# A change to a kernel

A Trainium2 kernel in raw Bass. Each change is traced through the code before it is run; then its result is given, and at the end why.

## The inputs

From the reference program:

~~~python
D_MODEL = 1024
BATCH = 1
SEQ = 1024
DEPTH = 1
DEC_BATCH = 8
DEC_SEQ = 16
PAST_LEN = 512
CHUNK = 64
Q_BLOCK = 128
MIX_DIM = D_MODEL
SSD_WIDTH = MIX_DIM // 2
SSD_HEADDIM = 64
SSD_HEADS = SSD_WIDTH // SSD_HEADDIM
SSD_GROUPS = 2
SSD_HPG = SSD_HEADS // SSD_GROUPS
SSD_STATE = 128
SSD_CONV = 4
SSD_CHUNK = CHUNK
SSD_CONV_DIM = SSD_WIDTH + 2 * SSD_GROUPS * SSD_STATE
DA_WIDTH = MIX_DIM - SSD_WIDTH
DA_DK = 64
DA_DV = 2 * DA_DK
DA_HEADS = DA_WIDTH // DA_DV
REL_BUCKETS = 32
REL_MAX_DIST = 128
D_FF = ((8 * D_MODEL // 3 + 127) // 128) * 128
FFN_CONV = 3
EPS = 1e-6
IN_DIM = SSD_WIDTH + SSD_CONV_DIM + SSD_HEADS + 3 * DA_WIDTH
SPLITS = [SSD_WIDTH,
          SSD_WIDTH + SSD_CONV_DIM,
          SSD_WIDTH + SSD_CONV_DIM + SSD_HEADS,
          SSD_WIDTH + SSD_CONV_DIM + SSD_HEADS + DA_WIDTH,
          SSD_WIDTH + SSD_CONV_DIM + SSD_HEADS + 2 * DA_WIDTH]
kernel_name = 'hybrid_ssd_diffattn_streaming_encoder_step'
~~~

The reference program's inputs, by name, type and shape:

~~~text
x_prompt: float32 [1, 1024, 1024]
x_sample: float32 [8, 16, 1024]
c_prompt: float32 [1, 1024]
c_sample: float32 [8, 1024]
cache_k: float32 [1, 8, 512, 4, 128]
cache_v: float32 [1, 8, 512, 4, 128]
state_ssm: float32 [1, 8, 8, 64, 128]
state_ssm_conv: float32 [1, 8, 3, 1024]
state_ffn_conv: float32 [1, 8, 2, 5632]
w_ada: float32 [1, 1024, 6144]
b_ada: float32 [1, 6144]
norm_mix_w: float32 [1, 1024]
w_in: float32 [1, 1024, 3080]
ssm_conv_w: float32 [1, 4, 1024]
ssm_conv_b: float32 [1, 1024]
ssm_dt_bias: float32 [1, 8]
ssm_a_log: float32 [1, 8]
ssm_d: float32 [1, 8]
ssm_norm_w: float32 [1, 512]
lambda_q1: float32 [1, 64]
lambda_k1: float32 [1, 64]
lambda_q2: float32 [1, 64]
lambda_k2: float32 [1, 64]
attn_subln_w: float32 [1, 128]
rel_bias: float32 [32, 4]
w_out: float32 [1, 1024, 1024]
norm_ffn_w: float32 [1, 1024]
w_up: float32 [1, 1024, 5632]
ffn_conv_w: float32 [1, 3, 5632]
ffn_conv_b: float32 [1, 5632]
w_down: float32 [1, 2816, 1024]
final_norm_w: float32 [1024]
~~~

## The kernel

This version passes the check below. Parts that the changes do not touch are left out, as marked.

~~~python
from contextlib import ExitStack
import numpy as np
import concourse.bass as bass
from concourse import mybir
F32 = mybir.dt.float32
F32R = mybir.dt.float32r
ALU = mybir.AluOpType
ACT = mybir.ActivationFunctionType
AX = mybir.AxisListType
P = 128
D = 1024
KT = D // P
SEQ, NB, TS, PAST = 1024, 8, 16, 512
T = SEQ + NB * TS
NT = T // P
# ... lines 16 to 20 left out
NCOND = 1 + NB
# ... lines 22 to 25 left out
TG = 384
NG = T // TG
XB_W = 3 + SEQ + NB * (TS + 3)
def constants():
# ... lines 30 to 41 left out
    c["future"] = np.where(i[None, :] // 64 > i[:, None] // 64, NEG, 0.0)
    hq = (i // 32) * TS + i % TS
    c["pick"] = hq[:, None] == np.arange(NH * TS)[None, :]
# ... lines 45 to 50 stand in the diff
    large = 8 + (np.log(np.maximum(n, 1).astype(np.float32) / np.float32(8)) / np.float32(np.log(16.0)) * np.float32(8)).astype(np.int32)
    bucket = np.where(rel > 0, 16, 0) + np.where(n < 8, n, np.minimum(large, 15))
    onehot = np.zeros((P, 384))
    onehot[bucket, np.arange(384)] = 1.0
    onehot[15] -= 1.0
    at, cols = 0, {}
    for k, v in c.items():
        cols[k] = (at, at + v.shape[1])
        at += v.shape[1]
    return np.concatenate([np.asarray(v, np.float32) for v in c.values()], 1), cols, onehot[0:32].astype(np.float32)
def build(nc, a, o):
# ... lines 62 to 67 left out
    gates_d = dram("gates_scratch", (2, NCOND, D))
    bias_d = dram("bias_scratch", (NH, 384))
    x2_d = dram("x2_scratch", (T, D))
# ... lines 71 to 73 left out
    def at(name, shape, off, dt=F32):
        n = int(np.prod(shape[1:])) * 4
        assert off + n <= top, (name, off + n - top)
        return nc.alloc_sbuf_tensor_at(name, shape, dt, offset=off)
    def keep(name, shape, dt=F32):
        off = cursor[0]
        cursor[0] = off + (int(np.prod(shape[1:])) * 4 + 31) // 32 * 32
        return at(name, shape, off, dt)
    class Region:
        def __init__(self, off, end):
            self.off, self.end = off, end
        def __call__(self, name, shape, dt=F32):
            off = self.off
            self.off = off + (int(np.prod(shape[1:])) * 4 + 31) // 32 * 32
            assert self.off <= self.end, (name, self.off - self.end)
            return at(name, shape, off, dt)
    CONST = keep("CONST", [P, NCONST])
    def C(name, rows=P, c0=0, c1=None):
        lo, hi = ccols[name]
        return CONST[0:rows, lo + c0:(hi if c1 is None else lo + c1)]
    WR = keep("weights_raw", [P, 3, D])
    WH = [keep(f"weights_hi{i}", [P, D], F32R) for i in range(3)]
    WL = [keep(f"weights_lo{i}", [P, D], F32R) for i in range(3)]
    xr_off = cursor[0]
    XR = keep("x_rows", [P, 2, D])
    VCOL = keep("vector_cols", [P, 21])
    BCOL = keep("b_ada_cols", [P, 48])
    SCOL = keep("mod_cols", [P, 4, KT, NCOND])
    AM = keep("scale_mix_cols", [P, KT, NCOND])
    AF = keep("scale_ffn_cols", [P, KT, NCOND])
# ... lines 104 to 119 left out
    R2 = R1 + 2 * KT * T * 4
    R3 = R2 + KT * T * 4
    R4 = R3 + 4 * T * 4
# ... lines 123 to 135 stand in the diff
    ONEHOT = r("bucket_of_distance", [32, 384])
    WA = [r(f"w_ada{i}", [P, KT, 512]) for i in range(3)]
    r = Region(R1, R2)
    HH = r("h_hi", [P, KT, T], F32R)
    HL = r("h_lo", [P, KT, T], F32R)
    XBC = at("xbc_T", [P, 8, T], R2)
    ZT = at("z_T", [P, 4, T], R3)
# ... lines 143 to 148 stand in the diff
    WDT = r("w_dt", [P, KT, HS])
# ... lines 150 to 155 stand in the diff
    second = Region(xr_off, xr_off + 8192)
    XD2 = [r("ssd_xdt_a", [P, 512]), second("ssd_xdt_b", [P, 512])]
    XDE2 = [r("ssd_xdt_end_a", [P, 512]), second("ssd_xdt_end_b", [P, 512])]
# ... lines 159 to 168 left out
    r = Region(R2, R3)
    QT = r("q_T", [P, NH, T])
    KTT = r("k_T", [P, NH, T])
    r = Region(R4, top)
    VTOK = r("v_rows", [P, NT, 512])
    tmpa_off = r.off
    TMPA = r("kv_tmp_a", [P, T])
    BIASP = at("bias_prompt", [P, NH, 256], tmpa_off)
    BIASS = at("bias_sample", [P, 144], tmpa_off + 4096)
    TMPB = at("kv_tmp_b", [P, T], xr_off)
    brev_off = tmpa_off + 4096 + 576
    BREV3 = at("bias_flipped_a", [P, 3, 256], brev_off)
    BREV1 = at("bias_flipped_b", [P, 256], xr_off + 4608)
    BREVS = at("bias_flipped_sample", [P, 144], xr_off + 4608 + 1024)
    r = Region(R1, R2)
    PR = r("probs", [P, 2, 2, D])
    attn_off = r.off
    ATT = r("attn", [P, 2, D])
    r = Region(r.off, R2)
    KC = r("k_cache", [P, 2, 4, 512])
    VC = [r("v_cache_a", [P, 4, 512]), at("v_cache_b", [P, 4, 512], R2)]
    OT = r("o_T", [P, NH, T])
    ATB = [r("attn_T_a", [P, D])]
    ATB.append(at("attn_T_b", [P, D], xr_off))
    KTS = at("k_cache_T", [P, 2, NH, 512], R1)
    r = Region(attn_off, attn_off + 8192)
# ... lines 195 to 198 left out
    r = Region(xr_off, xr_off + 8192)
    PX = r("probs_new", [P, NB, P])
    r = Region(xr_off + 4096, xr_off + 8192)
# ... lines 202 to 248 left out
    with ctx:
        PS = ctx.enter_context(nc.psum_tensor("PS", [P, 8, 512], F32))
        sems = {}
        def sem(name):
            if name not in sems:
                sems[name] = ctx.enter_context(nc.semaphore(name))
            return sems[name]
# ... lines 256 to 266 left out
        def phase_end(e, name):
            e.drain().then_inc(sem("phase_done"), 1)
            e.wait_ge(sem("phase_done"), 4 * (PHASES.index(name) + 1))
# ... lines 270 to 282 left out
        def cols_unit(w, c0):
            return w[0, :, c0:c0 + P].rearrange("(k p) n -> p k n", p=P)
# ... lines 285 to 288 left out
        for c0 in IN_COLS:
            units.append(cols_unit(a["w_in"], c0))
# ... lines 291 to 305 left out
        NU = len(units)
        UP0, DN0 = [0, 2 * FT * 2], [0, 2 * FT]
# ... lines 308 to 320 stand in the diff
                sp.dma_start(dst, src).then_inc(sem("setup_in"), 16)
            setup(CONST[:, :], const_dram[:, :])
            setup(CROW[0:1, :], a["c_prompt"])
            setup(CROW[1:NCOND, :], a["c_sample"])
            setup(VROW[0:8, :], a["norm_mix_w"].rearrange("o (k p) -> (o k) p", p=P))
            setup(VROW[8:16, :], a["norm_ffn_w"].rearrange("o (k p) -> (o k) p", p=P))
# ... lines 327 to 334 stand in the diff
            setup(RELB[:, :], a["rel_bias"])
            setup(ONEHOT[:, :], onehot_dram[:, :])
            setup(HB[:, 0, :], a["ssm_dt_bias"].to_broadcast([P, HS]))
            setup(HB[:, 1, :], a["ssm_a_log"].to_broadcast([P, HS]))
# ... lines 339 to 350 stand in the diff
                             else WR[:, n % 3, :], units[n]).then_inc(sem(f"w_raw{n % 3}"), 16)
        @block.tensor
        def _(pe):
            ident = C("ident")
            def turn(out, src, rows=P):
                return pe.transpose(out, src, C("ident", rows, 0, rows))
            pe.wait_ge(sem("setup_in"), 16 * N_SETUP)
            pe.wait_ge(sem("cond_silu"), 1)
            for k in range(KT):
                turn(PS[:, 0, k * NCOND:(k + 1) * NCOND], CROWS[:, k * P:(k + 1) * P], NCOND)
# ... lines 361 to 366 left out
              .then_inc(sem("setup_turned"), 1)
            def ada_sum(c):
# ... lines 369 to 383 stand in the diff
                for k in range(KT):
                    g = 32 * (k % 4)
                    mm = pe.matmul(PS[g:g + 32, 4 + c % 2, :], CT[:, k, :], WA[c % 3][:, k, :],
                                   start=(k < 4), stop=(k >= 4))
# ... lines 388 to 394 stand in the diff
                last = max([i for i in range(j) if banks[i] == banks[j]], default=None)
                if last is not None:
                    pe.wait_ge(sem("h_raw"), 2 * (n0 + last + 1))
                for half in range(2):
                    for k in range(4):
                        src = rows[:, j % 2, (4 * half + k) * P:(4 * half + k + 1) * P]
                        mm = turn(PS[:, banks[j] + half, k * P:(k + 1) * P], src)
                    mm.then_inc(sem("h_turned"), 1)
            def products(out, pairs, inc=None):
                n = len(pairs)
                for i, (wh, wl, xh, xl) in enumerate(pairs):
                    pe.matmul(out, wh, xh, start=(i == 0), stop=False)
# ... lines 407 to 421 stand in the diff
            for j in range(NT):
# ... lines 423 to 432 stand in the diff
                                HH[:, k, g * TG:(g + 1) * TG], HL[:, k, g * TG:(g + 1) * TG]) for k in range(KT)])
            mm.then_inc(sem("dt_raw"), 1)
# ... lines 435 to 445 left out
            for j in range(NT):
                up, af = (C("upto_p"), C("after_p")) if j < NPT else (C("upto_s"), C("after_s"))
                pe.matmul(PS[:, 7, j * 16:j * 16 + 8], up, DTA[:, j, :], start=True, stop=True)
                pe.matmul(PS[:, 7, j * 16 + 8:j * 16 + 16], af, DTA[:, j, :], start=True, stop=True)
            for pr in range(4):
                mm = pe.matmul(PS[:, 7, 144 + pr * NB:144 + (pr + 1) * NB], XD2[0][:, pr * P:(pr + 1) * P],
                               C("inblk"), start=True, stop=True)
            mm.then_inc(sem("sums"), 1)
            in_unit(11)
            def ssd_in(j):
# ... lines 456 to 461 left out
                else:
                    pe.wait_ge(sem("proj_out"), 36)
# ... lines 464 to 550 left out
            def kv_turn(i):
                src = KTT[:, i, :] if i < 4 else (TMPA if i % 2 == 0 else TMPB)[:, :]
                pe.wait_ge(sem("proj_out"), 3 * (16 + i + 1))
# ... lines 554 to 656 left out
            for i in range(NT):
# ... lines 658 to 660 left out
                pe.matmul(PS[:, i % 2, :], C("ones"), SQ[:, i % 2, :], start=True, stop=True).then_inc(sem("o_sum"), 1)
# ... lines 662 to 671 left out
            for g in range(3):
                for f in range(KT):
# ... lines 674 to 677 left out
                    else:
                        pe.wait_ge(sem("yo_lo"), ((f - 4) * T + (g + 1) * TG - 1) // 512 + 1)
                    for jj in range(3):
                        for half in range(2):
                            if f == 0 and g >= 1:
                                pe.wait_ge(sem("mix_out"), 6 * (g - 1) + 2 * jj + half + 1)
# ... lines 684 to 704 left out
            for grp in range(2):
# ... lines 706 to 727 left out
                for i in range(tiles // 3 * FT):
# ... lines 729 to 732 left out
                    for jj in range(3):
                        for half in range(2):
                            if f == 0 and gg >= 1:
                                pe.wait_ge(sem("down_out"), 6 * (gg - 1) + 2 * jj + half + 1)
                            lhs = slice(jj * P, (jj + 1) * P)
                            ws = slice(half * 512, (half + 1) * 512)
                            out = PS[:, 2 * jj + half, :]
# ... lines 740 to 743 left out
                            if f == FT - 1 and 2 * jj + half < 5:
                                mm.then_inc(sem("down_bank"), 1)
                    mm.then_inc(sem("down_used"), 1)
                    if grp == 0 and i in NORM_AT:
                        turn_tile(NT + 6, NORM_AT.index(i), N2[1], BANKS_3)
# ... lines 749 to 759 left out
        def _(ve):
            def ch(ins):
                step(ve, ins, "dve_step")
            def out(ins, name):
                step(ve, ins, name)
            ve.wait_ge(sem("setup_in"), 16 * N_SETUP)
            ch(ve.tensor_tensor(LQK[:, 0, :], LQK[:, 0, :], LQK[:, 1, :], ALU.mult))
            ch(ve.tensor_tensor(LQK[:, 2, :], LQK[:, 2, :], LQK[:, 3, :], ALU.mult))
            ch(ve.tensor_reduce(LAM[:, 0:1], LQK[:, 0, :], AX.X, ALU.add))
            ch(ve.tensor_reduce(LAM[:, 1:2], LQK[:, 2, :], AX.X, ALU.add))
            ve.wait_ge(sem("setup_turned"), 3)
            ch(ve.tensor_copy(VCOL[:, :], PS[:, 0, 80:101]))
            ch(ve.tensor_copy(BCOL[:, :], PS[:, 0, 104:152]))
            ch(ve.memset(CT[:, :, :], 0.0))
            out(ve.tensor_copy(CT[:, :, 0:NCOND], PS[:, 0, 0:72].rearrange("p (k c) -> p k c", k=KT)), "cond_T")
            ch(ve.tensor_copy(SSMC[:, :, :], PS[:, 1, 0:232].rearrange("p (k c) -> p k c", k=8)))
            out(ve.tensor_copy(BVEC[:, :], PS[0:NH, 2, 0:384]), "bias_vec")
# ... lines 777 to 805 stand in the diff
                    for half in range(2):
                        ve.wait_ge(sem("h_turned"), 2 * (n0 + jj) + half + 1)
                        if jj >= 2 and half == 0:
                            ve.wait_ge(sem("h_lo"), n0 + jj - 1)
                        j = tiles[jj]
                        src = PS[:, banks[jj] + half, :]
                        dst = raw[:, jj % 2, 4 * half:4 * half + 4, :]
                        k0 = 4 * half
                        if j < NPT:
                            for k in range(4):
                                ins = ve.tensor_scalar(dst[:, k, :], src[:, k * P:(k + 1) * P],
                                                       A[:, k0 + k, 0:1], SCOL[:, sh, k0 + k, 0:1], ALU.mult, ALU.add)
# ... lines 818 to 820 left out
                            out(ins, "h_raw")
                        else:
                            for k in range(4):
                                d3 = dst[:, k, :].rearrange("p (b t) -> p b t", b=NB)
                                s3 = src[:, k * P:(k + 1) * P].rearrange("p (b t) -> p b t", b=NB)
                                sc = A[:, k0 + k, 1:NCOND].unsqueeze(2).to_broadcast([P, NB, TS])
                                shf = SCOL[:, sh, k0 + k, 1:NCOND].unsqueeze(2).to_broadcast([P, NB, TS])
                                ch(ve.tensor_tensor(d3, s3, sc, ALU.mult))
                                ins = ve.tensor_tensor(d3, d3, shf, ALU.add)
                                if k < 3:
                                    ch(ins)
                            out(ins, "h_raw")
                first, end = {None: (0, len(tiles)), 0: (0, 3), 1: (3, len(tiles))}[part]
                for jj in range(first, end):
                    ve.wait_ge(sem("h_sd"), n0 + jj + 1)
                    ch(ve.reciprocal(STAT[:, 16 + jj:17 + jj], STAT[:, jj:jj + 1]))
                    out(ve.tensor_scalar(nbuf[:, jj % 2, :], XR[:, jj % 2, :], STAT[:, 16 + jj:17 + jj], None, ALU.mult),
                        "normed")
                    if jj >= 1:
# ... lines 840 to 847 stand in the diff
                X = XRAW[:, c % 2, :]
                smp = X[:, 3 + SEQ:XB_W].rearrange("p (b t) -> p b t", b=NB)
# ... lines 850 to 853 left out
                ve.wait_ge(sem("proj_out"), 3 * (c + 1))
# ... lines 855 to 858 left out
                for t in range(4):
# ... lines 860 to 864 left out
                    else:
                        ins = ve.scalar_tensor_tensor(out=A[:, 0:SEQ], in0=pi, scalar=w, in1=A[:, 0:SEQ],
                                                      op0=ALU.mult, op1=ALU.add)
                        mark(ins, "dve_step")
                        ins = ve.scalar_tensor_tensor(out=As, in0=si, scalar=w, in1=As, op0=ALU.mult, op1=ALU.add)
                        if t < 3:
                            ch(ins)
                        else:
# ... lines 873 to 878 stand in the diff
            ch(ve.tensor_tensor(DT[:, :, :], PS[:, 7, 0:NT * HS].rearrange("p (j h) -> p j h", j=NT),
                                HB[:, 0, :].unsqueeze(1).to_broadcast([P, NT, HS]), ALU.add))
# ... lines 881 to 884 left out
            ch(ve.scalar_tensor_tensor(out=DT[:, :, :], in0=DT[:, :, :], scalar=0.0, in1=DTT[:, 1, :, :],
                                       op0=ALU.max, op1=ALU.add))
            ch(ve.scalar_tensor_tensor(out=DTA[:, :, :], in0=DT[:, :, :], scalar=-1.0,
                                       in1=HB[:, 3, :].unsqueeze(1).to_broadcast([P, NT, HS]),
                                       op0=ALU.mult, op1=ALU.mult))
            out(ve.tensor_copy(XD2[0][:, :].rearrange("p (h n) -> p h n", h=HS),
                               DTA[:, NPT, :].unsqueeze(2).to_broadcast([P, HS, HP])), "dta")
            ch(ve.tensor_tensor(LAM[:, 2:3], LAM[:, 1:2], LAM[:, 0:1], ALU.subtract))
            ch(ve.tensor_scalar(LAM[:, 2:3], LAM[:, 2:3], -LAM0, None, ALU.add))
            ch(ve.scalar_tensor_tensor(out=LAM[:, 3:4], in0=C("map2"), scalar=LAM[:, 2:3], in1=C("map1"),
                                       op0=ALU.mult, op1=ALU.add))
# ... lines 896 to 901 stand in the diff
                return ap.rearrange("p (h n) -> p h n", n=n)
            def ssd_tile_in(j):
# ... lines 904 to 913 left out
                mark(ve.tensor_tensor(heads(XD[:, :]), xs, DT[:, j, :].unsqueeze(2).to_broadcast([P, HS, HP]), ALU.mult),
                     "xd")
                mark(ve.tensor_tensor(heads(YX[:, :]), xs, HB[:, 2, :].unsqueeze(2).to_broadcast([P, HS, HP]), ALU.mult),
# ... lines 917 to 920 left out
                for g in range(2):
                    ins = ve.tensor_tensor(s4[:, g, :, :], s4[:, g, :, :],
                                           CBM[:, g, :].unsqueeze(1).to_broadcast([P, 4, P]), ALU.mult)
                    mark(ins, "dve_step" if g == 0 else "ssd_m")
                again(ve, "ssd_read")
            def ssd_tile_out(j):
# ... lines 927 to 929 left out
                if j >= 1:
                    mark(ve.tensor_tensor(heads(Y2[:, :]), heads(PS[:, 6, :]),
                                          ESM[:, j * 16:j * 16 + 8].unsqueeze(2).to_broadcast([P, HS, HP]), ALU.mult),
                         "dve_step")
                if 1 <= j < NPT:
                    ve.wait_ge(sem("cd_exp"), j + 1)
                    mark(ve.tensor_tensor(heads(HT[:, :]), heads(HT[:, :]),
                                          CD[:, j % 2, :].unsqueeze(2).to_broadcast([P, HS, HP]), ALU.mult), "dve_step")
                if j >= 1:
                    again(ve, "dve_step")
                    ch(ve.tensor_tensor(YX[:, :], YX[:, :], Y2[:, :], ALU.add))
                mark(ve.tensor_tensor(YX[:, :], YX[:, :], PS[:, 5, :], ALU.add), "dve_step")
                if j == 0:
                    out(ve.tensor_copy(HT[:, :], PS[:, 7, :]), "ssd_state")
                elif j < NPT:
                    out(ve.tensor_tensor(HT[:, :], HT[:, :], PS[:, 7, :], ALU.add), "ssd_state")
# ... lines 946 to 984 left out
            for i in range(8):
                ve.wait_ge(sem("kv_turned"), i + 1)
                src = PS[:, 4:7, 0:TG].rearrange("p b (j n) -> p b j n", j=3)
                if i < 4:
                    if i >= 2:
                        ve.wait_ge(sem(f"k_stored{i % 2}"), 32)
                    dst = (TMPA if i % 2 == 0 else TMPB)[:, :].rearrange("p (b j n) -> p b j n", b=3, j=3)
                else:
                    dst = VTOK[:, :, (i - 4) * P:(i - 3) * P].rearrange("p (b j) n -> p b j n", b=3)
# ... lines 994 to 1134 left out
            def gate_and_add(bank_done, gates, X, tmp, read, added):
                def add(b):
# ... lines 1137 to 1166 left out
            for grp in range(2):
# ... lines 1168 to 1185 left out
                def conv(buf, dst, c, bias):
                    for t in range(3):
                        w = FFNC[:, c, t:t + 1]
                        for part in range(2 if grp else 1):
                            src = parts(buf, t)[part]
# ... lines 1191 to 1249 left out
        def _(ac):
# ... lines 1251 to 1253 left out
            def out(ins, name):
                step(ac, ins, name)
            def load(dst, src, name):
                dma_count[name] = dma_count.get(name, 0) + 16
                ac.dma_start(dst, src).then_inc(sem(name), 16)
            def of_samples(i):
                return bass.AP(gates_d.tensor, (i * NCOND + 1) * D, [[D, NB], [0, TS], [1, D]])
# ... lines 1261 to 1267 left out
            ac.wait_ge(sem("setup_in"), 16 * N_SETUP)
            out(ac.activation(CROWS[:, :], CROW[:, :], ACT.Silu), "cond_silu")
            for j in range(2):
                load(XR[:, j, :], x_all[j], f"xr_in{j}")
# ... lines 1272 to 1274 left out
            def norm_tiles(n0, tiles, src, nbuf, raw, hi, step_at=None):
                N = len(tiles)
                def fetch(jj):
                    load(XR[:, jj % 2, :], src(tiles[jj]), f"xr_in{jj % 2}")
                def split(jj):
                    ac.wait_ge(sem("h_raw"), 2 * (n0 + jj + 1))
                    if (n0, jj) == (NT, 0):
                        ac.wait_ge(sem("out_used"), 3 * KT)
                    c0 = jj * P
                    mark(ac.activation(hi[:, :, c0:c0 + P], raw[:, jj % 2, :, :], ACT.Copy), "h_hi")
                def tile(jj):
# ... lines 1286 to 1289 left out
                    out(ac.activation(STAT[:, jj:jj + 1], STAT[:, 48 + jj:49 + jj], ACT.Sqrt, bias=C("eps"),
                                      scale=1.0 / D), "h_sd")
                    if jj >= 1:
                        ac.wait_ge(sem("normed"), n0 + jj)
# ... lines 1294 to 1302 left out
                        tile(jj)
                if step_at in (None, 1 + N):
# ... lines 1305 to 1310 stand in the diff
                if n == 10:
                    mark(ac.activation(HB[:, 3, :], HB[:, 1, :], ACT.Exp), "act_step")
                    mark(ac.activation(LAM[:, 0:2], LAM[:, 0:2], ACT.Exp), "act_step")
                    ac.wait_ge(sem("dt_n"), 1)
                    ch(ac.activation(DTT[:, 0, :, :], DTT[:, 1, :, :], ACT.Exp))
                    out(ac.activation(DTT[:, 1, :, :], DTT[:, 0, :, :], ACT.Ln, bias=1.0), "dt_ln")
                if 2 <= n < 8:
# ... lines 1318 to 1324 stand in the diff
                    X = XRAW[:, n % 2, :]
                    c1 = min(TG, SEQ - g * TG)
                    ins = ac.activation(X[:, 3 + g * TG:3 + g * TG + c1], src[:, 0:c1], ACT.Copy)
                    if c1 < TG:
                        mark(ins, "act_step")
                        smp = X[:, 3 + SEQ:XB_W].rearrange("p (b t) -> p b t", b=NB)
                        ins = ac.activation(smp[:, :, 3:3 + TS], src[:, c1:TG].rearrange("p (b t) -> p b t", b=NB), ACT.Copy)
                    mark(ins, "proj_out")
# ... lines 1333 to 1337 left out
            def h0_load(pr):
                load(H0[pr].rearrange("p (b n) -> p b n", b=NB), h0_d[pr * P:(pr + 1) * P, :, :], f"h0_in{pr}")
# ... lines 1340 to 1368 left out
            for n in range(12, 24):
# ... lines 1370 to 1373 left out
                if i in (6, 7):
                    ac.wait_ge(sem("kv_turned"), i - 1)
# ... lines 1376 to 1382 stand in the diff
                    elif i < 4:
                        ins = ac.activation(KTT[:, i, cols], src, ACT.Copy)
                    else:
                        ins = ac.activation((TMPA if i % 2 == 0 else TMPB)[:, cols], src, ACT.Copy)
                    mark(ins, "proj_out")
            phase_end(ac, "proj_qkv")
            def kc_load(b):
                load(KC[:, b % 2, :, :], a["cache_k"][0, b].rearrange("(k p) h n -> p k (h n)", p=P), f"kc_in{b % 2}")
            def vc_load(b):
                load(VC[b % 2][:, :, :], a["cache_v"][0, b].rearrange("(k p) h n -> p k (h n)", p=P), f"vc_in{b % 2}")
# ... lines 1393 to 1398 left out
            for s in range(NBK + 2):
                if s < NBK:
# ... lines 1401 to 1404 left out
                    for m in range(2):
                        ac.wait_ge(sem("row_max"), 2 * s + m + 1)
                        mark(ac.activation(PR[:, q, m, 0:W], PSF[:, m * D:m * D + W], ACT.Exp,
# ... lines 1408 to 1469 left out
            for j in range(NT + 3):
# ... lines 1471 to 1474 left out
                if j >= 3:
                    i = j - 3
                    ac.wait_ge(sem("yo_raw"), i + 1)
                    c0 = 4 * T + i * 512
# ... lines 1479 to 1517 left out
            for grp in range(2):
# ... lines 1519 to 1534 left out
                for i, (u, g) in enumerate(UP_ORDER[grp]):
# ... lines 1536 to 1546 left out
                    src = PS[:, q % 8, 0:TG]
                    if grp == 0:
                        ins = ac.activation(U[:, 2 + g * TG:2 + (g + 1) * TG], src, ACT.Copy)
                    else:
                        mark(ac.activation(U[:, 2:258], src[:, 0:256], ACT.Copy), "act_step")
                        smp = U[:, 258:258 + NB * (TS + 2)].rearrange("p (b t) -> p b t", b=NB)
                        ins = ac.activation(smp[:, :, 2:2 + TS], src[:, 256:TG].rearrange("p (b t) -> p b t", b=NB),
# ... lines 1554 to 1560 left out
                for i in range(n // TG * FT):
# ... lines 1562 to 1565 left out
                    if i == 3:
                        ac.wait_ge(sem("gated"), FT * (grp + 1))
                        load(FG[:, :], gates_d[1, 0:1, :].to_broadcast([P, D]), "fg_in")
                        if grp == 0:
                            load(FNW[:, :], a["final_norm_w"].rearrange("(o d) -> o d", o=1).to_broadcast([P, D]), "fg_in")
                            load(FGS[:, :], of_samples(1), "fg_in")
                        for jj in range(3):
                            load(YA[:, jj, :], x2_d[tiles[jj] * P:(tiles[jj] + 1) * P, :], f"rows_in{jj}")
                    if grp == 0 and i in NORM_FETCH:
                        norm_tiles(NT + 6, [6, 7, 8], x2_tile, N2[1], N2R[1], FH[1], step_at=NORM_FETCH.index(i))
                    if i == FT:
                        last_norm(0, tiles)
                    if i == FT + 12:
                        for jj in range(3):
                            ac.wait_ge(sem(f"rows_out{jj}"), 16 * (3 + 1))
                            load(YA[:, jj, :], x2_tile(tiles[3 + jj]), f"rows_in{jj}")
# ... lines 1582 to 1584 left out
        def _(gp):
# ... lines 1586 to 1589 left out
                mark(gp.tensor_tensor(WL[n % 3][:, :], WR[:, n % 3, :], WH[n % 3][:, :].bitcast(F32), ALU.subtract), "w_lo")
            def store(dst, src, name):
                gp.dma_start(dst, src).then_inc(sem(name), 16)
# ... lines 1593 to 1602 stand in the diff
                c0 = jj * P
                mark(gp.tensor_tensor(lo[:, :, c0:c0 + P], raw[:, jj % 2, :, :],
                                      hi[:, :, c0:c0 + P].bitcast(F32), ALU.subtract), "h_lo")
            w_lo(0)
            w_lo(1)
            for jj in range(NT):
# ... lines 1609 to 1614 stand in the diff
            gp.wait_ge(sem("tails_stored"), 32)
            def store_state():
                gp.wait_ge(sem("state_rows"), 1)
                store(o["ssm_prompt"][0, 0].rearrange("(q h) p n -> (h p) q n", q=4),
                      Y2[:, :].rearrange("p (q n) -> p q n", q=4), "state_stored")
            for j in range(NT):
                mask = C("upto_p" if j < NPT else "upto_s").unsqueeze(1).to_broadcast([P, 2, P])
# ... lines 1622 to 1628 left out
                mark(gp.tensor_tensor(XDE2[j % 2][:, :].rearrange("p (h n) -> p h n", h=HS),
                                      XD2[j % 2][:, :].rearrange("p (h n) -> p h n", h=HS),
                                      ESM[:, j * 16 + 8:j * 16 + 16].unsqueeze(2).to_broadcast([P, HS, HP]), ALU.mult),
# ... lines 1632 to 1635 left out
            for pr in range(4):
                gp.wait_ge(sem("h_new"), pr + 1)
                store(hs_d[pr * P:(pr + 1) * P, :, :], H0[pr].rearrange("p (b n) -> p b n", b=NB), "h_stored")
# ... lines 1639 to 1641 left out
            store(BREV3[:, :, :], bass.AP(bias_d.tensor, 0, [[1, P], [384, 3], [1, 256]]), "bias_in")
            store(BREV1[:, :], bass.AP(bias_d.tensor, 3 * 384, [[1, P], [1, 256]]), "bias_in")
            for h in range(NH):
                for m in range(2):
                    r0 = 32 * h + TS * m
                    store(BREVS[r0:r0 + TS, :], bass.AP(bias_d.tensor, h * 384 + 112, [[1, TS], [1, 144]]), "bias_in")
            kp_d = o["k_prompt"][0, 0].rearrange("(j p) h n -> p j h n", p=P)
            ks_d = o["k_sample"][0].rearrange("b t h n -> (b t) h n")
            for n in range(12, 24):
                w_lo(n + 2)
                h = n - 18
                if 0 <= h < NH:
                    gp.wait_ge(sem("kv_rows"), h + 1)
                    rows = (TMPA if h % 2 == 0 else TMPB)[:, :].rearrange("p (j n) -> p j n", j=NT)
                    store(kp_d[:, :, h, :], rows[:, 0:NPT, :], f"k_stored{h % 2}")
                    store(ks_d[:, h, :], rows[:, NPT, :], f"k_stored{h % 2}")
# ... lines 1658 to 1668 left out
            for i in range(NT):
# ... lines 1670 to 1675 left out
                c0 = 4 * T + i * 512
# ... lines 1677 to 1754 left out
~~~

## The check

Each version is built for the chip and then run in the instruction-level simulator with its race detector on. The run must end, and the outputs must be finite and agree with the reference within bounds. A version can fail by a data race, a semaphore race, a deadlock, NaN or inf, wrong values, a read of memory that it has not written, or a refusal by the build. The simulator fills memory that was never written with NaN and refuses most reads of bytes that still belong to an earlier tile. The race detector takes semaphore waits and drains, with what follows from them, as order. Queue order serves between TensorE's matmuls and transposes, except in the row-tile case below; on another engine it does not order a compute instruction's write after an earlier compute instruction's read, whatever the distance. It also counts as data races, when nothing orders them, two engines on one PSUM bank and 32-partition quadrant, reads included; two matmuls from different row tiles of one tiling mode into one bank and quadrant; and two Pool instructions in which different Q7 cores both read or both write the same 16 partitions, the cores being counted from each operand's start partition. A wait on an engine's compute instruction covers its earlier compute instructions. Most reads of SBUF or PSUM bytes last written under another tensor's name are refused, padding included.

## Change 1, to the kernel above

~~~diff
--- before.py
+++ after.py
@@ -45,6 +45,8 @@
     m = (i // TS) % 2
     c["map1"], c["map2"] = (m == 0)[:, None], (m == 1)[:, None]
     c["cond_sum"] = (i % 32)[:, None] == np.arange(NCOND)[None, :]
+    c["cond_sum0"] = c["cond_sum"] & (i // 32 % 2 == 0)[:, None]
+    c["cond_sum1"] = c["cond_sum"] & (i // 32 % 2 == 1)[:, None]
     c["eps"] = np.full((P, 1), EPS)
     rel = np.arange(384) - 255
     n = np.abs(rel)
@@ -123,13 +125,10 @@
     r = Region(R1, top)
     CROW = r("cond_rows", [NCOND, D])
     CROWS = r("cond_silu", [NCOND, D])
-    CT = r("cond_T", [P, KT, 32])
     VROW = r("vector_rows", [21, P])
     BROW = r("b_ada_rows", [48, P])
-    BG = r("b_ada_gates", [NCOND, 2, D])
     SROW = r("ssm_conv_rows", [29, D])
     MR = r("mod_rows", [P, 2, 512])
-    GR = r("gate_rows", [NCOND, 4, 512])
     RELB = r("rel_bias_rows", [32, NH])
     BVEC = r("bias_by_distance", [NH, 384])
     LQK = r("lambda_vectors", [P, 4, DK])
@@ -143,6 +142,10 @@
     r = Region(R2 + 4 * T * 4, R3)
     HNORM = r("x_normed", [P, 2, D])
     HRAW = r("h_raw", [P, 2, KT, P])
+    r = Region(R3, R4)
+    UA = [r(f"w_ada_unit{i}", [P, D]) for i in range(4)]
+    MRL = r("mod_rows_late", [P, 512])
+    GR = at("gate_rows", [NCOND, 2, D], xr_off)
     r = Region(R4, top)
     XRAW = r("conv_in", [P, 2, XB_W])
     CACC = r("conv_acc", [P, 2, T])
@@ -150,6 +153,7 @@
     WDTH = r("w_dt_hi", [P, KT, HS], F32R)
     WDTL = r("w_dt_lo", [P, KT, HS], F32R)
     DTROW = r("dt_by_heads", [HS, T])
+    CT = r("cond_T", [P, KT, 32])
     TAILR = at("ssm_tail_rows", [27, D], xr_off)
     r = Region(R4, top)
     SEG = r("ssd_decay", [P, 2, HS, P])
@@ -308,13 +312,14 @@
         block = ctx.enter_context(nc.Block())
         x_all = [a["x_prompt"][0, j * P:(j + 1) * P, :] for j in range(NPT)] + \
                 [a["x_sample"].rearrange("b t d -> (b t) d")]
-        N_SETUP = 22
+        N_SETUP = 20
         OUT_NORM_AT = [4, 6]
         NORM_AT = [FT + 7 + 4 * jj for jj in range(3)]
         NORM_LOW = [NORM_AT[2], NORM_AT[2] + 2, NORM_AT[2] + 3]
         NORM_FETCH = [FT + 1] + [n - 2 for n in NORM_AT] + [NORM_AT[2] + 1]
         BANKS_1, BANKS_2, BANKS_3 = [4, 6] * 5, [6, 6, 6, 4, 6, 4], [6, 6, 6]
-        ADA_COLS = [0, 1, 2, 3, 6, 7, 8, 9]
+        LATE_SECTIONS = [2, 5, 3, 4]
+        PAIRS_AT_NORM = [2, 4, 6, 8]
         @block.sync
         def _(sp):
             def setup(dst, src):
@@ -327,8 +332,6 @@
             setup(VROW[16:20, :], a["ssm_norm_w"].rearrange("o (k p) -> (o k) p", p=P))
             setup(VROW[20:21, :], a["attn_subln_w"])
             setup(BROW[:, :], a["b_ada"].rearrange("o (k p) -> (o k) p", p=P))
-            setup(BG[:, 0, :], a["b_ada"][:, 2 * D:3 * D].to_broadcast([NCOND, D]))
-            setup(BG[:, 1, :], a["b_ada"][:, 5 * D:6 * D].to_broadcast([NCOND, D]))
             setup(SROW[0:4, :], a["ssm_conv_w"][0])
             setup(SROW[4:5, :], a["ssm_conv_b"])
             setup(SROW[5:29, :], a["state_ssm_conv"][0].rearrange("b t c -> (b t) c"))
@@ -339,12 +342,27 @@
             setup(HB[:, 2, :], a["ssm_d"].to_broadcast([P, HS]))
             for i, n in enumerate(("lambda_q1", "lambda_k1", "lambda_q2", "lambda_k2")):
                 setup(LQK[:, i, :], a[n].to_broadcast([P, DK]))
-            for c in range(12):
+            for c in range(4):
                 if c >= 3:
                     sp.wait_ge(sem("ada_used"), c - 2)
                 sp.dma_start(WA[c % 3][:, :, :], a["w_ada"][0, :, c * 512:(c + 1) * 512]
                              .rearrange("(k p) n -> p k n", p=P)).then_inc(sem(f"ada_in{c % 3}"), 16)
+            def pair_in(i):
+                sp.wait_ge(sem("ada_used"), 4 + max(0, i - 1))
+                c0 = LATE_SECTIONS[i // 4] * D
+                for t in range(2):
+                    k = 2 * (i % 4) + t
+                    sp.dma_start(UA[2 * (i % 2) + t][:, :], a["w_ada"][0, k * P:(k + 1) * P, c0:c0 + D])\
+                      .then_inc(sem(f"ada_in{i % 2}"), 16)
             for n in range(NU):
+                if n == 3:
+                    pair_in(0)
+                    pair_in(1)
+                if n in (4, 5):
+                    pair_in(n - 2)
+                if 5 <= n < 11:
+                    pair_in(4 + 2 * (n - 5))
+                    pair_in(5 + 2 * (n - 5))
                 if n >= 3:
                     sp.wait_ge(sem("w_lo"), n - 2)
                 sp.dma_start(WR[:, n % 3, :].rearrange("p (k n) -> p k n", k=KT) if len(units[n].shape) == 3
@@ -369,15 +387,12 @@
                 pe.wait_ge(sem("ada_row"), c + 1)
                 if c >= 2:
                     pe.wait_ge(sem("ada_sum_out"), c - 1)
-                if c in ADA_COLS:
-                    for k in range(4):
-                        mm = pe.matmul(PS[:, 6 + c % 2, k * NCOND:(k + 1) * NCOND], MR[:, c % 2, k * P:(k + 1) * P],
-                                       C("cond_sum"), start=True, stop=True)
-                else:
-                    mm = pe.matmul(PS[0:NCOND, 6 + c % 2, :], C("cond_sum"), MR[:, c % 2, :], start=True, stop=True)
+                for k in range(4):
+                    mm = pe.matmul(PS[:, 6 + c % 2, k * NCOND:(k + 1) * NCOND], MR[:, c % 2, k * P:(k + 1) * P],
+                                   C("cond_sum"), start=True, stop=True)
                 mm.then_inc(sem("ada_summed"), 1)
             pe.wait_ge(sem("cond_T"), 1)
-            for c in range(12):
+            for c in range(4):
                 pe.wait_ge(sem(f"ada_in{c % 3}"), 16 * (c // 3 + 1))
                 if c >= 2:
                     pe.wait_ge(sem("ada_row"), c - 1)
@@ -388,7 +403,7 @@
                 mm.then_inc(sem("ada_used"), 1)
                 if c >= 1:
                     ada_sum(c - 1)
-            ada_sum(11)
+            ada_sum(3)
             phase_end(pe, "ada")
             def turn_tile(n0, j, rows, banks):
                 pe.wait_ge(sem("normed"), n0 + j + 1)
@@ -407,15 +422,46 @@
                     pe.matmul(out, wh, xl, start=False, stop=False)
                     mm = pe.matmul(out, wl, xh, start=False, stop=(i == n - 1))
                 return mm
+            def late_pair(i):
+                pe.wait_ge(sem(f"ada_in{i % 2}"), [32, 16][i % 2] + 32 * (i // 2 + 1))
+                if i % 4 == 0 and i:
+                    pe.wait_ge(sem("ada_row"), 4 + i // 4)
+                for t in range(2):
+                    for half in range(2):
+                        g = 32 * (2 * t + half)
+                        mm = pe.matmul(PS[g:g + 32, 3, :], CT[:, 2 * (i % 4) + t, :],
+                                       UA[2 * (i % 2) + t][:, half * 512:(half + 1) * 512],
+                                       start=(i % 4 == 0), stop=(i % 4 == 3))
+                mm.then_inc(sem("ada_used"), 1)
+            def late_sum(s):
+                pe.wait_ge(sem("ada_row"), 4 + s + 1)
+                if s == 0:
+                    pe.wait_ge(sem("h_raw"), 2 * NT)
+                else:
+                    pe.wait_ge(sem("ada_sum_out"), 4 + s)
+                if s < 2:
+                    for half in range(2):
+                        mm = pe.matmul(PS[0:NCOND, 4 + half, :], C(f"cond_sum{half}"), MRL[:, :], start=True, stop=True)
+                else:
+                    for k in range(KT):
+                        mm = pe.matmul(PS[:, 6, k * NCOND:(k + 1) * NCOND], MRL[:, (k % 4) * P:(k % 4 + 1) * P],
+                                       C(f"cond_sum{k // 4}"), start=True, stop=True)
+                mm.then_inc(sem("ada_summed"), 1)
+            def late_slot(n):
+                if n % 2 == 0:
+                    late_sum(n // 2)
+                if n < 6:
+                    late_pair(4 + 2 * n)
+                    late_pair(5 + 2 * n)
             def in_unit(n, groups=range(NG)):
                 pe.wait_ge(sem("w_lo"), n + 1)
                 for g in groups:
                     if n == 0:
                         pe.wait_ge(sem("h_lo"), 3 * (g + 1))
                     q = 3 * n + g
-                    if q >= 4:
-                        pe.wait_ge(sem("proj_out"), q - 3)
-                    mm = products(PS[:, q % 4, 0:TG],
+                    if q >= 3:
+                        pe.wait_ge(sem("proj_out"), q - 2)
+                    mm = products(PS[:, q % 3, 0:TG],
                                   [(WH[n % 3][:, k * P:(k + 1) * P], WL[n % 3][:, k * P:(k + 1) * P],
                                     HH[:, k, g * TG:(g + 1) * TG], HL[:, k, g * TG:(g + 1) * TG]) for k in range(KT)])
                     mm.then_inc(sem("proj"), 1)
@@ -423,10 +469,16 @@
                 turn_tile(0, j, HNORM, BANKS_1)
                 if j in (5, 8):
                     in_unit(0, [j // 3 - 1])
+                if j in PAIRS_AT_NORM:
+                    late_pair(PAIRS_AT_NORM.index(j))
             in_unit(0, [2])
+            late_slot(0)
             for n in range(1, 9):
                 in_unit(n)
+                if n < 7:
+                    late_slot(n)
             pe.wait_ge(sem("wdt_split"), 2)
+            pe.wait_ge(sem("ada_sum_out"), 8)
             for g in range(NG):
                 mm = products(PS[0:HS, 4 + g, 0:TG],
                               [(WDTH[:, k, :], WDTL[:, k, :],
@@ -777,29 +829,24 @@
             ch(ve.tensor_scalar(VCOL[:, 20:21], VCOL[:, 20:21], OUT_SCALE, None, ALU.mult))
             def ada_out(c):
                 ve.wait_ge(sem("ada_summed"), c + 1)
-                if c in ADA_COLS:
-                    k0 = 4 * (c % 2)
-                    sec = [0, 0, 1, 1, None, None, 2, 2, 3, 3][c]
-                    out(ve.tensor_tensor(SCOL[:, sec, k0:k0 + 4, :],
-                                         PS[:, 6 + c % 2, 0:4 * NCOND].rearrange("p (k c) -> p k c", k=4),
-                                         BCOL[:, 4 * c:4 * c + 4].unsqueeze(2).to_broadcast([P, 4, NCOND]), ALU.add),
-                        "ada_sum_out")
-                else:
-                    i = [4, 5, 10, 11].index(c)
-                    out(ve.tensor_tensor(GR[:, i, :], PS[0:NCOND, 6 + c % 2, :],
-                                         BG[:, i // 2, (i % 2) * 512:(i % 2 + 1) * 512], ALU.add), "ada_sum_out")
-            for c in range(12):
+                k0 = 4 * (c % 2)
+                out(ve.tensor_tensor(SCOL[:, c // 2, k0:k0 + 4, :],
+                                     PS[:, 6 + c % 2, 0:4 * NCOND].rearrange("p (k c) -> p k c", k=4),
+                                     BCOL[:, 4 * c:4 * c + 4].unsqueeze(2).to_broadcast([P, 4, NCOND]), ALU.add),
+                    "ada_sum_out")
+            for c in range(4):
                 ve.wait_ge(sem("ada_used"), c + 1)
                 if c >= 2:
                     ve.wait_ge(sem("ada_summed"), c - 1)
                 out(ve.tensor_copy(MR[:, c % 2, :], PS[:, 4 + c % 2, :]), "ada_row")
                 if c >= 1:
                     ada_out(c - 1)
-            ada_out(11)
-            for dst, sec, v0 in ((AM, 1, 0), (AF, 3, 8)):
+            ada_out(3)
+            def scale_cols(dst, sec, v0):
                 ch(ve.scalar_tensor_tensor(out=dst[:, :, :], in0=SCOL[:, sec, :, :], scalar=1.0,
                                            in1=VCOL[:, v0:v0 + 8].unsqueeze(2).to_broadcast([P, KT, NCOND]),
                                            op0=ALU.add, op1=ALU.mult))
+            scale_cols(AM, 1, 0)
             phase_end(ve, "ada")
             def norm_tiles(n0, tiles, A, sh, nbuf, raw, banks, part=None):
                 def raw_tile(jj):
@@ -840,8 +887,24 @@
                         raw_tile(jj - 1)
                 if end == len(tiles):
                     raw_tile(end - 1)
+            def late_row(s):
+                ve.wait_ge(sem("ada_used"), 4 + 4 * s + 4)
+                if s:
+                    ve.wait_ge(sem("ada_summed"), 4 + s)
+                out(ve.tensor_copy(MRL[:, :], PS[:, 3, :]), "ada_row")
+            def late_out(s):
+                ve.wait_ge(sem("ada_summed"), 4 + s + 1)
+                if s < 2:
+                    ve.wait_ge(sem("wdt_in"), 48)
+                    out(ve.tensor_tensor(GR[:, s, :].rearrange("c (a n) -> c a n", a=2), PS[0:NCOND, 4:6, :],
+                                         GR[:, s, :].rearrange("c (a n) -> c a n", a=2), ALU.add), "ada_sum_out")
+                else:
+                    out(ve.tensor_tensor(SCOL[:, s, :, :], PS[:, 6, 0:KT * NCOND].rearrange("p (k c) -> p k c", k=KT),
+                                         BCOL[:, 8 * s + 8:8 * s + 16].unsqueeze(2).to_broadcast([P, KT, NCOND]),
+                                         ALU.add), "ada_sum_out")
             norm_tiles(0, list(range(NT)), AM, 0, HNORM, HRAW, BANKS_1)
-            ve.wait_ge(sem("wdt_in"), 16)
+            late_row(0)
+            ve.wait_ge(sem("wdt_in"), 48)
             out(ve.tensor_copy(WDTH[:, :, :], WDT[:, :, :]), "wdt_split")
             out(ve.tensor_tensor(WDTL[:, :, :], WDT[:, :, :], WDTH[:, :, :].bitcast(F32), ALU.subtract), "wdt_split")
             for c in range(8):
@@ -873,6 +936,11 @@
                             out(ins, "conv")
                 mark(ve.tensor_copy(TAIL[:, c, 0:3], X[:, SEQ:SEQ + 3]), "dve_step")
                 out(ve.tensor_copy(TAIL[:, c, 3:27].rearrange("p (b t) -> p b t", b=NB), smp[:, :, TS:TS + 3]), "tails")
+                if c % 2 == 0 and c < 7:
+                    late_out(c // 2)
+                elif c < 6:
+                    late_row(c // 2 + 1)
+            scale_cols(AF, 3, 8)
             ve.wait_ge(sem("dt_raw"), 1)
             out(ve.tensor_copy(DTROW[:, :].rearrange("p (g n) -> p g n", g=NG), PS[0:HS, 4:7, 0:TG]), "dt_by_heads")
             ve.wait_ge(sem("dt_turned"), 1)
@@ -896,6 +964,7 @@
             ve.wait_ge(sem("sums"), 1)
             out(ve.tensor_copy(SM[:, :], PS[:, 7, 0:176]), "sums_out")
             ve.wait_ge(sem("tails_turned"), 1)
+            ve.wait_ge(sem("gates_out"), 32)
             out(ve.tensor_copy(TAILR[:, :].rearrange("p (a n) -> p a n", a=2), PS[0:27, 4:6, :]), "tail_rows")
             ve.wait_ge(sem("decays"), 1)
             def heads(ap, n=HP):
@@ -1305,6 +1374,9 @@
                     for jj in range(max(0, N - 2), N):
                         split(jj)
             norm_tiles(0, list(range(NT)), lambda j: x_all[j], HNORM, HRAW, HH)
+            ac.wait_ge(sem("normed"), NT)
+            load(GR[:, 0, :], a["b_ada"][:, 2 * D:3 * D].to_broadcast([NCOND, D]), "wdt_in")
+            load(GR[:, 1, :], a["b_ada"][:, 5 * D:6 * D].to_broadcast([NCOND, D]), "wdt_in")
             load(WDT[:, :, :], a["w_in"][0, :, 1536:1544].rearrange("(k p) n -> p k n", p=P), "wdt_in")
             for n in range(12):
                 w_hi(n + 2)
@@ -1318,7 +1390,7 @@
                     ac.wait_ge(sem("tails"), n - 1)
                 for g in range(NG):
                     ac.wait_ge(sem("proj"), 3 * n + g + 1)
-                    src = PS[:, (3 * n + g) % 4, 0:TG]
+                    src = PS[:, (3 * n + g) % 3, 0:TG]
                     if n >= 8:
                         mark(ac.activation(ZT[:, n - 8, g * TG:(g + 1) * TG], src, ACT.Silu), "proj_out")
                         continue
@@ -1376,7 +1448,7 @@
                 for g in range(NG):
                     q = 3 * n + g
                     ac.wait_ge(sem("proj"), q + 1)
-                    src = PS[:, q % 4, 0:TG]
+                    src = PS[:, q % 3, 0:TG]
                     cols = slice(g * TG, (g + 1) * TG)
                     if i < 0:
                         ins = ac.activation(QT[:, n - 12, cols], src, ACT.Copy, scale=DK ** -0.5)
@@ -1593,10 +1665,6 @@
             gp.wait_ge(sem("bias_vec"), 1)
             store(bias_d[:, :], BVEC[:, :], "bias_out")
             gp.wait_ge(sem("bias_out"), 16)
-            gp.wait_ge(sem("ada_sum_out"), 12)
-            for i in range(2):
-                store(gates_d[i], GR[:, 2 * i:2 * i + 2, :].rearrange("c a n -> c (a n)"), "gates_out")
-            gp.wait_ge(sem("gates_out"), 32)
             phase_end(gp, "ada")
             def norm_tile(n0, jj, raw, hi, lo):
                 gp.wait_ge(sem("h_hi"), n0 + jj + 1)
@@ -1609,6 +1677,9 @@
                 norm_tile(0, jj, HRAW, HH, HL)
             for n in range(12):
                 w_lo(n + 2)
+                if n in (1, 3):
+                    gp.wait_ge(sem("ada_sum_out"), 4 + n // 2 + 1)
+                    store(gates_d[n // 2], GR[:, n // 2, :], "gates_out")
             gp.wait_ge(sem("tail_rows"), 1)
             store(o["ssm_conv_prompt"][0, 0], TAILR[0:3, :], "tails_stored")
             store(o["ssm_conv_sample"][0].rearrange("b t c -> (b t) c"), TAILR[3:27, :], "tails_stored")
~~~

### Trace

1. Hunks in order.
   - Constants: `cond_sum0` and `cond_sum1`, 2 × 9 columns.
   - Setup region: CT, BG and GR leave.
   - New region R3..R4: UA ×4 and MRL. GR goes to `xr_off`.
   - CT lands after DTROW in the R4 region.
   - `N_SETUP` 20, and the lists `LATE_SECTIONS` and `PAIRS_AT_NORM`.
   - SP: two BG setups removed; WA loop 12→4; `pair_in` woven into the unit loads.
   - PE: early loop of 4; `late_pair` (bank 3), `late_sum` (banks 4, 5, 6), `late_slot`; projection banks `q % 3`; wait `ada_sum_out` 8 before dt.
   - DVE: `ada_out` for 4; `scale_cols`, `late_row`, `late_out`; `wdt_in` 48; wait `gates_out` 32 before TAILR.
   - ACT: two GR loads on `wdt_in`; `% 3` twice.
   - Pool: gate stores move from the ada phase into the unit loop.

2. Constants. `i // 32 % 2 == 0` picks quadrants 0 and 2, the other mask 1 and 3. Both are [128, 9] boolean matrices cast to fp32 by the final concatenation, and `C()` finds them by `cols`. CONST grows 72 bytes; BG and the old GR leave another region.

3. Space. UA 4×4096 + MRL 2048 = 18432 bytes = 4·T·4 with T = 1152, exactly R3..R4. In R4: XRAW 9432→9440, CACC 9216 (18656), three 256-byte tensors (19424), DTROW 4608 (24032), CT 1024: end 25056. VTOK plus the temporaries reach R4+18432+4672+3072 = 26176 under the same `top`, so CT fits.

4. Does the setup region reach the moved tensors? It starts at R1 and its list ends near R1+71 KB, while R3 is R1+110592. So UA and CT do not share bytes with CROW, WA and the rest. `N_SETUP` falls by the two removed `setup` calls.

5. Semaphore `ada_in`. Early c = 0 and 3 put 32 on `ada_in0`; c = 1 puts 16 on `ada_in1`. Each pair adds 32. PE waits `[32, 16][i % 2] + 32 * (i // 2 + 1)`: pair 0 at 64, pair 1 at 48, pair 15 at 272. Could pair i+2 feed pair i's wait? `pair_in(i)` waits `ada_used` ≥ 4+i−1, which is pair i−2 consumed, so pair i+2 is issued only after pair i. Two DMAs share a count, but only their full total is awaited. The same wait guards UA slots `2 * (i % 2) + t`.

6. SP order. n=3: pairs 0, 1 (`ada_used` 4). n=4: pair 2 (5). n=5: pairs 3, 4, 5 (6, 7, 8). n=6: pairs 6, 7 (9, 10). n=10: pairs 14, 15 (17, 18). Could a blocked SP starve PE of units? PE runs pairs 0–3 at j = 2, 4, 6, 8, needing only unit 0 meanwhile. At n=6 pairs 4, 5 of slot 0 are needed, after unit 0. At n=10, pairs 12, 13 of slot 4 are needed, and units 0–9 are already issued. No cycle appears there.

7. Slots. Slot 0: sum 0, pairs 4, 5; slot 1: 6, 7; slot 2: sum 1, 8, 9; slot 3: 10, 11; slot 4: sum 2, 12, 13; slot 5: 14, 15; slot 6: sum 3. `late_row(1)` runs at DVE c=1, wanting `ada_used` 12 (pair 7, slot 1) and `ada_summed` 5. Sum 1 wants `ada_row` 6 and `ada_sum_out` 5 (c=0). Sum 3 wants `ada_row` 8 (c=5, `ada_used` 20) and `ada_sum_out` 7 (c=4). Each DVE c needs only projection unit c, already issued on PE before that slot. `late_out(3)` at c=6 brings `ada_sum_out` to 8 for dt. Progress holds to the end.

8. Bank 3. Do four column tiles accumulating there clash? Each uses all 128 rows, so no two row tiles differ. The Trainium skill's PSUM page says `first_mm` clears only the bank's quadrants that the matmul writes, so four `start=(i % 4 == 0)` groups on quadrants 0, 32, 64, 96 are independent. Pair 4 waits `ada_row` 5, the DVE copy out of bank 3; pairs 8 and 12 wait 6 and 7. The DVE copy waits all four pairs.

9. Are projections out of bank 3? `q % 3` gives banks 0–2; group q waits `proj_out` ≥ q−2, that is, group q−3 evacuated. q = 0, 1, 2 need none, all from `in_unit(0)`. ACT reads `(3 * n + g) % 3` and `q % 3`, matching. Groups at j = 5 and 8 run before ACT evacuates, safely. SSD's bank uses are in left-out lines; the visible wait there is `proj_out` 36.

10. Sum banks. Sum 0 writes 4 and 5 after `h_raw` 18, the last DVE reads of the turn banks. Sums 1 and 3 wait for the preceding DVE read; dt on banks 4–6 waits 8. The same-engine MRL rewrite waits `ada_summed` 4+s.

11. Arithmetic. Quadrant 2t+half holds k = t, t+2, t+4, t+6, and the mask sums both t. For s ≥ 2, output chunk k uses columns `k % 4` with mask `k // 4`, correct. `LATE_SECTIONS` [2, 5, 3, 4]: s=2 → shift section 3, BCOL 24:32, SCOL 2; s=3 → section 4, BCOL 32:40, SCOL 3. These match the old `sec` table, and `scale_cols(AF, 3, 8)` follows s=3. Gate biases come from 2D and 5D as before, into gates 0 and 1.

12. GR over XR. ACT loads after `normed` NT, when DVE has read the last XR; ACT's own reads precede `h_sd`, on which DVE waited. `late_out` waits 48, the total of three `wdt_in` loads, so GR is written under its name before the in-place add. One input is PSUM and one SBUF, 9 partitions at 0: legal for DVE.

13. Store and reuse. Pool n=1 waits `ada_sum_out` 5, n=3 waits 6; both follow w_lo(3) and w_lo(5), enough for PE slot 2. DVE waits `gates_out` 32 before TAILR overwrites GR, and the Pool stores precede its `tail_rows` wait, so no cycle. Later gate readers are past subsequent phase barriers.

14. ZT over UA and MRL. ACT first writes ZT after `proj` 25, from `in_unit(8)`. PE's last UA read is slot 5 and its last MRL read slot 6; matmuls complete in order by the Trainium skill's TensorE page. CT is overlaid only by the SSD tensors, first written after `dt_raw` or later on the printed lines.

15. No fault was found. The riskiest access is GR's DMA write over XR and its later replacement by TAILR; `ac.wait_ge(sem("normed"), NT)` and the `gates_out` 32 wait close it. Left-out SSD bank use and the unseen `top` slack leave some doubt. The forecast is a pass.

Verdict before the run: it passes the check (chance of passing: 84 in 100).

### Result

The version passed the check. It also gave the right result on a Trainium2 chip.

## Why change 1 passed

A near version failed with a data race:

~~~text
PsumBankConflict: PSUM bank conflict (core 0): PE WRITE(PS) and the earlier DVE READ(PS) both use PSUM bank 6, partitions 0-31, and nothing orders them: the earlier instruction is DVE instruction #212 and engine PE is only synchronized with DVE instructions through #199.
Prior Instruction I-10459 : DVE TensorTensor wait:S[ada_summed]>=8 out=[dt.float32@mod_cols_60_set+216:[[288, 128], [1, 72]]] in=[dt.float32@PS_set+3072:[[4096, 128], [1, 72]], dt.float32@b_ada_cols_59_set+32:[[48, 128], [1, 8], [0, 9]]] op=AluOpType.add  update:S[ada_sum_out]++1
[cut]
~~~

From that version to this one:

~~~diff
--- before.py
+++ after.py
@@ -479,4 +479,5 @@
                     late_slot(n)
             pe.wait_ge(sem("wdt_split"), 2)
+            pe.wait_ge(sem("ada_sum_out"), 8)
             for g in range(NG):
                 mm = products(PS[0:HS, 4 + g, 0:TG],
~~~

The weak spot is PSUM bank 6 at the change from the late modulation sums to the dt products. `late_sum(3)` writes `PS[:, 6, ...]`, and DVE's `late_out(3)` reads it at c=6. The dt product with g=2 then writes `PS[0:HS, 4 + g, 0:TG]`: bank 6, partitions 0–7. `pe.wait_ge(sem("ada_sum_out"), 8)` orders the two. The count is 4 early outs plus 4 late ones, so 8 means that `late_out(3)` is done.

The near version lacks only that line. Its message names the DVE TensorTensor that waits `ada_summed`>=8 and reads `PS_set+3072` (6 × 512), with output at 216 = 3 × 72: `late_out(3)`. The PE write is likely dt's g=2, since the message does not print it.

No other wait on PE reaches that read. `wdt_split` is earlier on DVE. The waits in units 7 and 8 are on `proj_out` and `w_lo`; on ACT, `tails` reaches n−1 = 6 at n=7, which is c=5. Slot 6's `ada_row` 8 is also c=5, likely #199.

The rule comes from the message and the check: two engines on one bank and quadrant need an order, reads included. The Trainium skill's PSUM page agrees, and has the chip raise `PSUM_COLLISION`. The near version on a chip: not run.

The trace in hindsight. The forecast was right. Step 10 decided it: "dt on banks 4–6 waits 8", though it does not show that no other wait would cover `late_out(3)`; steps 7 and 10 have the counts.

Step 14 is false where it says "CT is overlaid only by the SSD tensors". CT lies at R4+24032 to R4+25056, and `BREV3` at R4+23104 to R4+26176 covers it. Pool stores `BREV3` after its SSD loop, long after PE's last CT read in slot 5, so nothing breaks.

Step 9 left the SSD banks, step 12 ACT's reads of XR and step 15 the `top` slack to left-out lines. The pass settles these for the check, and the right chip result agrees.

To carry over. When late work borrows PSUM banks that a later matmul group writes, find the last read of each bank by another engine and a PE wait that covers that read, such as one on it or on a later compute instruction of that engine; waits that reach only earlier instructions of that engine do not cover it.
